# A change to a kernel

A Trainium2 kernel in Tile. Each change is traced through the code before it is run; then its result is given, and at the end why.

## The inputs

From the reference program:

~~~python
D_MODEL = 1024
BATCH = 1
SEQ = 256
DEPTH = 2
N_META = 16
BLOCK = 128
N_A_LAYERS = DEPTH // 2
N_B_LAYERS = DEPTH - N_A_LAYERS
CONV_WIDTH = 31
N_HEADS = 8
HEAD_DIM = D_MODEL // (2 * N_HEADS)
V_DIM = 2 * HEAD_DIM
ROT_DIM = HEAD_DIM // 4
ROPE_THETA = 500000.0
PEER_HEADS = 8
PEER_KEYS = 128
PEER_EXPERTS = PEER_KEYS * PEER_KEYS
PEER_HALF = 128
PEER_QDIM = 2 * PEER_HALF
PEER_TOPK = 16
PEER_CHUNK = 128
EPS = 1e-6
kernel_name = "yoco_conformer_diffattn_peer"
_drawn_inputs = setup_inputs
def setup_inputs(seed: int = 0) -> dict:
    key = jax.random.key(seed)
    ks = jax.random.split(key, 32)
    D = D_MODEL
    nrm = lambda k, shape, scale: jax.random.normal(k, shape, jnp.float32) * scale
    gain = lambda k, shape: 1.0 + 0.01 * jax.random.normal(k, shape, jnp.float32)
    return {
        "x": nrm(ks[0], (BATCH, SEQ, D), 1.0),
        "meta_tokens": nrm(ks[1], (N_META, D), 1.0),
        "a_norm_g": gain(ks[2], (N_A_LAYERS, D)),
        "a_pw1_w": nrm(ks[3], (N_A_LAYERS, D, 2 * D), D ** -0.5),
        "a_pw1_b": nrm(ks[4], (N_A_LAYERS, 2 * D), 0.01),
        "a_dw_w": nrm(ks[5], (N_A_LAYERS, CONV_WIDTH, D), CONV_WIDTH ** -0.5),
        "a_dw_b": nrm(ks[6], (N_A_LAYERS, D), 0.01),
        "a_ln_g": gain(ks[7], (N_A_LAYERS, D)),
        "a_ln_b": nrm(ks[8], (N_A_LAYERS, D), 0.01),
        "a_pw2_w": nrm(ks[9], (N_A_LAYERS, D, D), D ** -0.5),
        "a_pw2_b": nrm(ks[10], (N_A_LAYERS, D), 0.01),
        "kv_norm_g": gain(ks[11], (D,)),
        "w_kv": nrm(ks[12], (D, 2 * N_HEADS * HEAD_DIM + N_HEADS * V_DIM), D ** -0.5),
        "b_norm_g": gain(ks[13], (N_B_LAYERS, D)),
        "b_wq": nrm(ks[14], (N_B_LAYERS, D, 2 * N_HEADS * HEAD_DIM), D ** -0.5),
        "b_lambda_q1": nrm(ks[15], (N_B_LAYERS, HEAD_DIM), 0.1),
        "b_lambda_k1": nrm(ks[16], (N_B_LAYERS, HEAD_DIM), 0.1),
        "b_lambda_q2": nrm(ks[17], (N_B_LAYERS, HEAD_DIM), 0.1),
        "b_lambda_k2": nrm(ks[18], (N_B_LAYERS, HEAD_DIM), 0.1),
        "b_subln_g": gain(ks[19], (N_B_LAYERS, V_DIM)),
        "b_wo": nrm(ks[20], (N_B_LAYERS, N_HEADS * V_DIM, D), D ** -0.5),
        "f_norm_g": gain(ks[21], (DEPTH, D)),
        "f_wq": nrm(ks[22], (DEPTH, D, PEER_HEADS * PEER_QDIM), D ** -0.5),
        "f_subkey1": nrm(ks[23], (DEPTH, PEER_KEYS, PEER_HALF), PEER_HALF ** -0.5),
        "f_subkey2": nrm(ks[24], (DEPTH, PEER_KEYS, PEER_HALF), PEER_HALF ** -0.5),
        "f_u": nrm(ks[25], (DEPTH, PEER_EXPERTS, D), D ** -0.5),
        "f_v": nrm(ks[26], (DEPTH, PEER_EXPERTS, D), D ** -0.5),
        "final_norm_g": gain(ks[27], (D,)),
    }
def setup_inputs(seed=0):
    import zlib
    import numpy as np
    out = dict(_drawn_inputs(seed))
    spreads = {}
    factors = {'a_norm_g': 8.0,
     'a_pw1_b': 5.938,
     'a_dw_b': 2.875,
     'a_ln_g': 6.556,
     'a_ln_b': 6.433,
     'a_pw2_b': 3.569,
     'kv_norm_g': 8.0,
     'b_norm_g': 8.0,
     'b_lambda_k2': 4.131,
     'b_subln_g': 8.0,
     'f_norm_g': 8.0,
     'f_wq': 3.056,
     'f_subkey1': 3.121,
     'f_subkey2': 3.115,
     'f_u': 3.423,
     'f_v': 3.048,
     'final_norm_g': 6.238}
    for name, (base, spread) in spreads.items():
        noise = np.random.default_rng([zlib.crc32(name.encode()), seed]).standard_normal(out[name].shape)
        drawn = base * np.exp(spread * noise) if base else spread * noise
        out[name] = __import__('jax').numpy.asarray(drawn.astype(out[name].dtype))
    for name, factor in factors.items():
        out[name] = (out[name] * factor).astype(out[name].dtype)
    return out
~~~

## The kernel

This version passes the check below. Parts that the changes do not touch are left out, as marked.

~~~python
import math
from contextlib import ExitStack
import numpy as np
import concourse.bass as bass
import concourse.tile as tile
from concourse import mybir
F32 = mybir.dt.float32
F32R = mybir.dt.float32r
I32 = mybir.dt.int32
U32 = mybir.dt.uint32
AF = mybir.ActivationFunctionType
ALU = mybir.AluOpType
AX = mybir.AxisListType
P = 128
D = 1024
ND = D // P
M = 16
N = 256
T = M + N
CW = 31
# ... lines 21 to 23 left out
VECS = ["a_norm", "dw_b", "ln_g", "ln_b", "pw2_b", "kv_norm", "b_norm", "f_norm0", "f_norm1",
        "pw1_ba", "pw1_bg"]
VI = {n: i for i, n in enumerate(VECS)}
C_IDENT, C_IOTA, C_FOLD = 0, 128, 256
# ... lines 28 to 41 stand in the diff
    c = np.zeros((P, CW_TOT), np.float32)
    c[:, C_IDENT:C_IDENT + P] = np.eye(P, dtype=np.float32)
    c[:, C_IOTA:C_IOTA + P] = np.arange(P, dtype=np.float32)[None]
    for p in range(P):
# ... lines 46 to 52 left out
    ct = np.ones((P, T), np.float32)
    st = np.zeros((P, T), np.float32)
    for comp in range(2):
        for half in range(2):
            b = comp * 64 + half * 8
            ct[b:b + 8] = cos.T
# ... lines 59 to 66 stand in the diff
    V, S, PE, SY, GP = nc.vector, nc.scalar, nc.tensor, nc.sync, nc.gpsimd
    PSUM = bass.MemoryType.PSUM
    root = ExitStack()
    def pool(st, name, bufs, side="left", space=None):
        kw = dict(name=name, bufs=bufs)
        if space is not None:
            kw["space"] = space
        else:
            kw["side"] = side
# ... lines 76 to 82 stand in the diff
    rawp = pool(stc, "raw", 3, "right")
    hlp = pool(stc, "hl", 5, "right")
    hT = cp.tile([P, ND, T], F32, name="hT")
    vec = cp.tile([P, len(VECS), ND], F32, name="vec")
# ... lines 87 to 93 left out
    ident = cst[:, C_IDENT:C_IDENT + P]
    iota = cst[:, C_IOTA:C_IOTA + P]
    fold = cst[:, C_FOLD:C_FOLD + M]
    def vcol(name, dt):
        return vec[:, VI[name], dt:dt + 1]
    def bank():
        return psp.tile([P, 512], F32, name="mm", bufs=4)
    def half_pair():
        return [psp.tile([P, 512], F32, name="acc", bufs=2) for _ in range(2)]
    H = ND // 2
# ... lines 104 to 106 left out
        def __init__(self, src, n, quick=False):
# ... lines 108 to 134 left out
        def fetch(self):
            if self.at < len(self.blocks):
                w = wpool.tile([P, ND, P], F32, name="w")
                SY.dma_start(out=w, in_=self.blocks[self.at])
                self.held.append(w)
                self.at += 1
# ... lines 141 to 153 left out
    def mm24(out, parts, xh, xl, c0, n, halves=(0, 1)):
# ... lines 155 to 161 left out
    def rsqrt(wk, ps_ap, n, scale, tag="", then=None):
# ... lines 163 to 165 left out
        V.tensor_scalar(out=v, in0=ps_ap, scalar1=scale, scalar2=EPS, op0=ALU.mult, op1=ALU.add)
# ... lines 167 to 169 left out
        V.reciprocal(out=r, in_=s)
        V.tensor_tensor(out=s, in0=r, in1=r, op=ALU.mult)
        V.scalar_tensor_tensor(out=s, in0=s, scalar=-0.5, in1=v, op0=ALU.mult, op1=ALU.mult)
        V.scalar_tensor_tensor(out=r, in0=s, scalar=1.5, in1=r, op0=ALU.add, op1=ALU.mult)
        return r
    def pair(src, d, n):
        s0 = keep.tile([P, T], F32, name="sa", bufs=4)[:, 0:n]
        s1 = keep.tile([P, T], F32, name="sb", bufs=2)[:, 0:n]
        S.activation(s0, src(d), AF.Square)
        S.activation(s1, src(d + 1), AF.Square)
# ... lines 180 to 192 stand in the diff
        return r
    def spread_rows(rt, chunks, n):
        tp = bank()
        for j, (c, w) in enumerate(chunks):
            PE.matmul(tp[:, c:c + w], lhsT=rt[0:w, j:j + 1].to_broadcast([w, P]), rhs=ident[0:w, 0:w],
                      start=True, stop=True)
        return tp[:, 0:n]
    def mm8(out, w, x, c0, n):
        for j in range(ND):
            PE.matmul(out, lhsT=w[:, j, :], rhs=x[:, j, c0:c0 + n], start=(j == 0), stop=(j == ND - 1))
    def split_x(src, hi, lo):
        S.activation(hi, src, AF.Copy)
        V.tensor_tensor(out=lo, in0=src, in1=hi.bitcast(F32), op=ALU.subtract)
    def gain_split(gname, xh, xl, c0, n):
        for d in range(ND):
            S.activation(xh[:, d, :], hT[:, d, c0:c0 + n], AF.Copy, scale=vcol(gname, d))
            V.scalar_tensor_tensor(out=xl[:, d, :], in0=hT[:, d, c0:c0 + n], scalar=vcol(gname, d),
                                   in1=xh[:, d, :].bitcast(F32), op0=ALU.mult, op1=ALU.subtract)
# ... lines 211 to 254 stand in the diff
        dw = lp.tile([P, ND, CW], F32, name="dw")
        SY.dma_start(out=dw, in_=a["dw"])
        xh = lp.tile([P, ND, T], F32R, name="xh")
        xl = lp.tile([P, ND, T], F32R, name="xl")
        gain_split("a_norm", xh, xl, 0, T)
# ... lines 260 to 266 stand in the diff
                rstd = up.tile([P, T], F32, name="rbc", bufs=1)
                S.activation(rstd, spread_rows(stat(sqs, ALL, "c", then=AF.Sigmoid), ALL, T), AF.Copy)
                box["r"] = rstd
            rstd = box["r"]
# ... lines 271 to 278 left out
            u = up.tile([P, CW - 1 + T], F32, name="u", bufs=LAG + 2)
            V.memset(u[:, 0:CW - 1], 0.0)
            V.tensor_tensor(out=u[:, CW - 1:], in0=acc[:, :T], in1=rstd, op=ALU.mult)
            V.scalar_tensor_tensor(out=u[:, CW - 1:], in0=u[:, CW - 1:], scalar=vcol("pw1_ba", i),
# ... lines 283 to 365 stand in the diff
        def constants():
            SY.dma_start(out=mask, in_=a["cst"][:, C_MASK:C_MASK + P])
# ... lines 368 to 382 stand in the diff
        def gained(gname, c0, n, x):
            for d in range(ND):
                S.activation(x[:, d, :], hT[:, d, c0:c0 + n], AF.Copy, scale=vcol(gname, d))
        def inputs(*widths):
            x = wk.tile([P, ND * T], F32, name="xin", bufs=1)
            r, c = [], 0
            for n in widths:
# ... lines 390 to 416 stand in the diff
            pu = wk.tile([P, M], U32, name="pu")
            scr = wk.tile([P, M * M], F32, name="scr2", bufs=1)
            top16(cand.rearrange("p a b -> p (a b)"), ts, pu, scr)
            return ts, pu
        def resolve(pu, idx, out):
            ru = wk.tile([P, 2, M], U32, name="ru")
            V.tensor_scalar(out=ru[:, 0], in0=pu, scalar1=4, scalar2=None, op0=ALU.logical_shift_right)
            V.tensor_scalar(out=ru[:, 1], in0=pu, scalar1=15, scalar2=None, op0=ALU.bitwise_and)
            rf = wk.tile([P, 2, M], F32, name="rf")
            V.tensor_copy(rf, ru)
            xf = wk.tile([P, 2, M], F32, name="xf")
            V.tensor_copy(xf, idx)
            oh = wk.tile([P, 2 * M, M], F32, name="oh", bufs=1)
            V.tensor_tensor(out=oh, in0=rf.rearrange("p a b -> p (a b)").unsqueeze(2).to_broadcast([P, 2 * M, M]),
                            in1=iota[:, 0:M].unsqueeze(1).to_broadcast([P, 2 * M, M]), op=ALU.is_equal)
            oh4 = oh.rearrange("p (h k) r -> p h k r", h=2)
            V.tensor_tensor(out=oh4, in0=oh4, in1=xf.unsqueeze(2).to_broadcast([P, 2, M, M]), op=ALU.mult)
            ev = wk.tile([P, 2, M], F32, name="ev")
            V.tensor_reduce(out=ev, in_=oh4, axis=AX.X, op=ALU.add)
            V.scalar_tensor_tensor(out=ev[:, 0], in0=ev[:, 0], scalar=128.0, in1=ev[:, 1], op0=ALU.mult, op1=ALU.add)
            V.tensor_copy(out, ev[:, 0])
        def gates(ts, rts, g):
            sm = wk.tile([P, 1], F32, name="sm")
            V.tensor_scalar(out=g, in0=ts, scalar1=ts[:, 0:1], scalar2=None, op0=ALU.subtract)
            S.activation(g, g, AF.Exp, scale=rts, accum_out=sm)
# ... lines 442 to 475 stand in the diff
            for half in range(2):
                mps = bank()
                for h in range(8):
                    PE.matmul(mps[:, 0:P], lhsT=zz[:, half, h, :], rhs=sk[:, 0, half, :],
                              start=(h == 0), stop=(h == 7))
                scr = wk.tile([P, P], F32, name="scr")
                top16(mps[:, 0:P], mvals[:, half], midx[:, half], scr)
                yield
            tv, pu = candidates(mvals[:, 0], mvals[:, 1])
# ... lines 485 to 488 left out
            chosen[0, 2, 0] = (meidx, mgate)
            yield
        class Phase:
            def __init__(self, layer, t, heads):
                self.layer, self.t, self.heads = layer, t, heads
# ... lines 494 to 502 stand in the diff
                    c0, n = cols(self.t)
                    for d in range(ND):
                        PE.matmul(self.acc[d // H][:, (d % H) * P:(d % H + 1) * P], lhsT=hT[:, d, c0:c0 + n],
                                  rhs=ident, start=(d % H == 0), stop=False, skip_group_check=True)
            def end(self):
                self.done = True
# ... lines 509 to 515 stand in the diff
                  (1, 0): Phase(1, 0, 8), (1, 1): Phase(1, 1, 8)}
        class Group:
            def __init__(self, layer, t, h):
                self.ph, self.h = phases[layer, t], h
# ... lines 520 to 534 stand in the diff
                S.activation(d, d, AF.Gelu, scale=self.ph.rt)
            def weigh(self, k):
# ... lines 537 to 543 stand in the diff
                    self.ph.sums()
                first = fresh and self.layer == 0
                last = k == M - 1 and self.h == self.ph.heads - 1
                out = self.ph.acc
# ... lines 548 to 552 left out
                    g = wk.tile([P, P], F32, name="dg", bufs=4)
                    S.activation(g, ident, AF.Copy, scale=w)
                for half in range(2):
                    PE.matmul(out[half], lhsT=g, rhs=r[:, half * 512:(half + 1) * 512], start=first, stop=last,
                              skip_group_check=self.layer == 1)
                if last:
                    self.ph.end()
        def wait(layer, t):
            while not phases[layer, t].done:
                yield True
        def fold_meta():
            mo = phases[0, 2].row
            tp = bank()
# ... lines 566 to 569 left out
        def fold_rows(t):
            c0, n = cols(t)
            row = phases[0, t].row
            for half in range(2):
                tp = bank()
                for j in range(H):
                    d = half * H + j
                    PE.transpose(tp[:, j * P:(j + 1) * P], row[:, d * P:(d + 1) * P], ident)
                h_ = hT[:, half * H:(half + 1) * H, c0:c0 + n]
                V.tensor_tensor(out=h_, in0=tp.rearrange("p (d m) -> p d m", d=H), in1=h_, op=ALU.add)
# ... lines 580 to 591 stand in the diff
            V.tensor_tensor(out=lpr, in0=lv[:, :, 0], in1=lv[:, :, 1], op=ALU.mult)
            lps = bank()
            PE.matmul(lps[:, 0:2], lhsT=one1[0:64, :].to_broadcast([64, P]), rhs=lpr, start=True, stop=True)
            S.activation(lam, lps[:, 0:2], AF.Exp)
            V.scalar_tensor_tensor(out=lam[:, 0:1], in0=lam[:, 0:1], scalar=LAM_INIT, in1=lam[:, 1:2],
                                   op0=ALU.add, op1=ALU.subtract)
            V.tensor_scalar(out=subg, in0=subg, scalar1=1.0 - LAM_INIT, scalar2=None, op0=ALU.mult)
        def attention(t):
# ... lines 600 to 606 stand in the diff
            rt = stat(squares(lambda d: hT[:, d, c0:c0 + n], n), chunks, "a%d" % t)
            yield
# ... lines 609 to 617 stand in the diff
            yield
            gained("b_norm", q0_, P, xb)
            yield
            if t == 0:
                box["kT"] = lp.tile([P, 8, T], F32, name="zk")
            kT = box["kT"]
            if t == 0:
# ... lines 625 to 632 stand in the diff
                for h in range(h0, h0 + m):
                    V.tensor_scalar(out=osb[:, h], in0=osb[:, h], scalar1=r[:, h - h0:h - h0 + 1], scalar2=None,
                                    op0=ALU.mult)
                    tp = bank()
                    PE.transpose(tp[:, 0:P], osb[:, h], ident)
# ... lines 638 to 640 left out
            for h in range(8):
                acc = bank()
                mm8(acc[:, :n], weights.get(), xk, 0, n)
                rotate(acc, n, rope[:, 0, c0:c0 + n], rope[:, 1, c0:c0 + n], kT[:, h, c0:c0 + n])
                yield
# ... lines 646 to 652 stand in the diff
                mx = wk.tile([P, 2], F32, name="mx")
                scs = []
                for c in range(2):
                    sc = bank()
                    PE.matmul(sc[:, 0:nk], lhsT=qT[c * 64:(c + 1) * 64, :], rhs=kT[c * 64:(c + 1) * 64, h, 0:nk],
                              start=True, stop=True)
                    scs.append(sc)
                for c in range(2):
                    sc = scs[c]
# ... lines 662 to 670 stand in the diff
                acc = bank()
                if t == 0:
                    mm8(acc[:, :n], w, xk, 0, n)
                    vt = wk.tile([P, n], F32, name="vt", bufs=1)
                    S.activation(vt, acc[:, :n], AF.Copy)
                    tp = bank()
# ... lines 677 to 691 left out
                at = wk.tile([P, 3, P], F32, name="at", bufs=1)
# ... lines 693 to 703 left out
                sq = wk.tile([P, P], F32, name="osq", bufs=1)
# ... lines 705 to 707 left out
            for b in range(ND):
                acc = bank()
# ... lines 710 to 712 left out
        def ready_layer1(t):
            c0, n = cols(t)
            ph = phases[1, t]
            rt = stat(squares(lambda d: hT[:, d, c0:c0 + n], n), [(0, P)], "f%d" % t)
            ph.rt = rt[:, 0:1]
            yield
# ... lines 719 to 725 stand in the diff
        def final(t):
# ... lines 727 to 740 stand in the diff
                                       op0=ALU.mult, op1=ALU.mult)
                SY.dma_start(out=out_ap[t * P:(t + 1) * P, k * 512:(k + 1) * 512], in_=y)
# ... lines 743 to 778 stand in the diff
            tp = bank()
# ... lines 780 to 786 stand in the diff
            lambdas()
            yield from wait(0, 0)
            yield from fold_rows(0)
            yield from wait(0, 2)
            fold_meta()
            yield
            yield from attention(0)
            yield from ready_layer1(0)
            yield from wait(0, 1)
# ... lines 796 to 802 stand in the diff
        order = [(0, 0, h) for h in range(8)]
        bg = background()
        order.insert(META_AT, (0, 2, 0))
        order += [(l, t, h) for l, t in ((0, 1), (1, 0), (1, 1)) for h in range(8)]
        credit, left, slots = 0.0, True, []
        total = M * len(order)
        for s in range(total + SUB + VLAG):
            if s < total:
                if s % M == 0:
                    key = order[s // M]
                    while key not in chosen:
                        assert not next(bg), key
                    cur = Group(*key)
                    if cur.ph.xps is None:
# ... lines 817 to 826 stand in the diff
                while left and credit >= 1.0:
                    credit -= 1.0
                    said = next(bg, 0)
                    left = said != 0
# ... lines 831 to 838 left out
            if s % SUB == SUB - 1 and s < total:
                cur.gelu(s % M - SUB + 1)
        for _ in bg:
            pass
# ... lines 843 to 851 stand in the diff
def pcols(v):
    return v.reshape(-1, P).T
def pack_inputs(i):
    i = {k: np.asarray(v) for k, v in i.items()}
# ... lines 856 to 863 left out
    sk = np.stack([i["f_subkey1"], i["f_subkey2"]], axis=1).transpose(0, 3, 1, 2)
    r = {
# ... lines 866 to 869 left out
        "pw1": pack_blocks(pw1),
        "pw2": pack_blocks(i["a_pw2_w"][0]),
        "wkvq": np.stack([pack_blocks(wkv[:, :D]), pack_blocks(i["b_wq"][0]), pack_blocks(wkv[:, D:])],
                         axis=1).reshape(3 * ND, P, ND, P),
# ... lines 874 to 883 stand in the diff
        "subg": i["b_subln_g"][0].reshape(P, 1),
    }
    return {k: np.ascontiguousarray(v) for k, v in r.items()}
# ... lines 887 to 899 left out
~~~

## The check

Each version is built for the chip and then run in the instruction-level simulator with its race detector on. The run must end, and the outputs must be finite and agree with the reference within bounds. A version can fail by a data race, a semaphore race, a deadlock, NaN or inf, wrong values, a read of memory that it has not written, or a refusal by the build. The simulator fills memory that was never written with NaN and refuses most reads of bytes that still belong to an earlier tile. Tile gives a tile its slot at its first write; tiles of one tag take their slots in the order in which the code first writes them, while other ready work may be reordered; a deadlock over slots is found when the kernel is built.

## Change 1, to the kernel above

~~~diff
--- before.py
+++ after.py
@@ -28,14 +28,16 @@
 C_LOW = 272
 C_MASK = C_LOW
 C_ROPE = C_MASK + 128
-CW_TOT = C_ROPE + 4 * T
-PE_TAPS = 13
-LAG = 3
-NU = 9
-NV = 12
+CW_TOT = C_ROPE + 2 * T
+JOINT_TAPS = 14
+FIRST_TAPS = 16
+REST_TAPS = 12
+LATE = (5, 6, 7)
+LAG = 2
+NR = 10
 NW = 5
-VLAG = 2
-SUB = 4
+VLAG = 1
+SUB = 2
 META_AT = 8
 RATE = {(0, 0): 1.15, (0, 1): 1.1, (1, 0): 1.2, (1, 1): 0.3}
 def shape_consts():
@@ -59,8 +61,6 @@
             st[b:b + 8] = sin.T if half else -sin.T
     c[:, C_ROPE:C_ROPE + T] = ct
     c[:, C_ROPE + T:C_ROPE + 2 * T] = st
-    c[:, C_ROPE + 2 * T:C_ROPE + 3 * T] = ct * np.float32(0.125)
-    c[:, C_ROPE + 3 * T:C_ROPE + 4 * T] = st * np.float32(0.125)
     return c
 def build(tc, a, out_ap):
     nc = tc.nc
@@ -76,7 +76,7 @@
         return st.enter_context(tc.tile_pool(**kw))
     cp = pool(root, "consts", 1)
     wpool = pool(root, "w", NW)
-    vrp = pool(root, "vr", NV)
+    rp = pool(root, "rows", NR)
     keep = pool(root, "keep", 1)
     psp = pool(root, "pst", 1, space=PSUM)
     stc = ExitStack()
@@ -180,13 +180,13 @@
         V.tensor_tensor(out=s0, in0=s0, in1=s1, op=ALU.add)
         return s0
     def squares(src, n):
-        return [pair(src, d, n) for d in range(0, ND, 2)]
+        return (pair(src, d, n) for d in range(0, ND, 2))
     def stat(sq, chunks, tag, then=None):
         tp = bank()
         for i, x in enumerate(sq):
             for j, (c, w) in enumerate(chunks):
                 PE.matmul(tp[:, j:j + 1], lhsT=x[:, c:c + P], rhs=one1, start=(i == 0 and j == 0),
-                          stop=(i == len(sq) - 1), skip_group_check=True)
+                          stop=(i == H - 1), skip_group_check=True)
         n = len(chunks)
         r = keep.tile([P, n], F32, name="st" + tag)
         V.tensor_copy(r, rsqrt(keep, tp[:, 0:n], n, 1.0 / D, tag="n%d" % n, then=then))
@@ -211,44 +211,63 @@
     ALL = [(0, M), (M, P), (M + P, P)]
     PART = [(0, M + P, [(0, M), (M, P)]), (M + P, P, [(0, P)])]
     cc = keep.tile([P, 3 * D], F32, name="vcc")[:, 0:ND * T].rearrange("p (d t) -> p d t", d=ND)
-    ycat = keep.tile([P, ND * T], F32, name="oo")
     meanw = keep.tile([P, 1], F32, name="meanw")
     V.memset(meanw, 1.0 / D)
+    means = {}
+    def mean_part(i, c0, n):
+        if not means:
+            means["t"] = psp.tile([P, D], F32, name="xps", bufs=1)
+        PE.matmul(means["t"][:, c0:c0 + n], lhsT=meanw.to_broadcast([P, P]), rhs=cc[:, i, c0:c0 + n],
+                  start=len(means) == 1, stop=i == ND - 1, skip_group_check=True)
+        means[i, c0] = True
     def layer_norm(part):
         c0, n, chunks = PART[part]
-        mean = bank()
-        for d in range(ND):
-            PE.matmul(mean[:, :n], lhsT=meanw.to_broadcast([P, P]), rhs=cc[:, d, c0:c0 + n], start=(d == 0),
-                      stop=(d == ND - 1))
-        yield
         def centred(d):
             x = cc[:, d, c0:c0 + n]
-            V.tensor_tensor(out=x, in0=x, in1=mean[:, :n], op=ALU.subtract)
+            V.tensor_tensor(out=x, in0=x, in1=means["t"][:, c0:c0 + n], op=ALU.subtract)
             return x
         sq = []
         for d in range(0, ND, 2):
             sq.append(pair(centred, d, n))
             yield
         rt = stat(sq, chunks, "ln%d" % part, then=AF.Silu)
+        yield
         rs = spread_rows(rt, chunks, n)
-        yield
-        y = ycat[:, ND * c0:ND * (c0 + n)].rearrange("p (d n) -> p d n", d=ND)
         for d in range(ND):
-            t = keep.tile([P, T], F32, name="sb", bufs=2)[:, 0:n]
-            V.tensor_tensor(out=t, in0=cc[:, d, c0:c0 + n], in1=rs, op=ALU.mult)
-            S.activation(y[:, d, :], t, AF.Silu, scale=vcol("ln_g", d), bias=vcol("ln_b", d))
-            yield
-        normed[part] = y
-    normed = {}
+            x = cc[:, d, c0:c0 + n]
+            V.tensor_tensor(out=x, in0=x, in1=rs, op=ALU.mult)
+            S.activation(x, x, AF.Silu, scale=vcol("ln_g", d), bias=vcol("ln_b", d))
+            if d % 4 == 3:
+                yield
     pw2 = []
-    def point(part):
+    def point(part, after=None):
         c0, n, _ = PART[part]
+        together = 3 if part == 0 else 0
+        accs = [bank() for _ in range(together)]
+        for d in range(ND if together else 0):
+            for b, acc in enumerate(accs):
+                PE.matmul(acc[:, :n], lhsT=pw2[b][:, d, :], rhs=cc[:, d, c0:c0 + n], start=(d == 0),
+                          stop=(d == ND - 1))
         for b in range(ND):
-            acc = bank()
-            mm8(acc[:, :n], pw2[b], normed[part], 0, n)
             h_ = hT[:, b, c0:c0 + n]
-            V.scalar_tensor_tensor(out=h_, in0=acc[:, :n], scalar=vcol("pw2_b", b), in1=h_, op0=ALU.add, op1=ALU.add)
-            yield
+            if b < together:
+                acc = accs[b]
+            else:
+                acc = bank()
+                if part:
+                    PE.matmul(acc[:, :n], lhsT=ident, rhs=h_, start=True, stop=False)
+                for d in range(ND):
+                    PE.matmul(acc[:, :n], lhsT=pw2[b][:, d, :], rhs=cc[:, d, c0:c0 + n],
+                              start=(d == 0 and not part), stop=(d == ND - 1))
+            if part:
+                S.activation(h_, acc[:, :n], AF.Identity, bias=vcol("pw2_b", b))
+            else:
+                V.scalar_tensor_tensor(out=h_, in0=acc[:, :n], scalar=vcol("pw2_b", b), in1=h_, op0=ALU.add,
+                                       op1=ALU.add)
+            if after is not None:
+                after(b)
+            yield
+    box = {}
     def conv():
         st = ExitStack()
         lp = pool(st, "cl", 1, "right")
@@ -260,7 +279,7 @@
         sqs = squares(lambda d: hT[:, d, :], T)
         up = pool(st, "cu", 3, "right")
         dg = pool(st, "cd", 4, "right")
-        held, us, box = {}, {}, {}
+        held, us = {}, {}
         def cb(b, acc):
             i = b // 2
             if b == 0:
@@ -283,83 +302,108 @@
                                    in1=held.pop(i), op0=ALU.add, op1=ALU.mult)
             us[i] = u
             if i >= LAG:
-                for _ in taps([i - LAG], 0, T):
-                    pass
-        diags = {}
-        def taps(tiles, c0, n, hold=False):
-            cps = {}
-            for i in tiles:
-                cps[i] = psp.tile([P, 512], F32, name="acc", bufs=2)
-                for k in range(PE_TAPS):
-                    if (i, k) in diags:
-                        g = diags.pop((i, k))
-                    else:
-                        g = dg.tile([P, P], F32, name="dk" if hold else "dg", bufs=2 * PE_TAPS if hold else 4)
-                        S.activation(g, ident, AF.Copy, scale=dw[:, i, k:k + 1])
-                        if hold:
-                            diags[i, k] = g
-                    PE.matmul(cps[i][:, :n], lhsT=g, rhs=us[i][:, c0 + k:c0 + k + n], start=(k == 0),
-                              stop=(k == PE_TAPS - 1))
-            for k in range(PE_TAPS, CW):
-                for i in tiles:
-                    y = cc[:, i, c0:c0 + n]
-                    x = us[i][:, c0 + k:c0 + k + n]
-                    if k == PE_TAPS:
-                        V.tensor_scalar(out=y, in0=x, scalar1=dw[:, i, k:k + 1], scalar2=vcol("dw_b", i),
-                                        op0=ALU.mult, op1=ALU.add)
-                    else:
-                        V.scalar_tensor_tensor(out=y, in0=x, scalar=dw[:, i, k:k + 1], in1=y,
-                                               op0=ALU.mult, op1=ALU.add)
-                    yield
-            for i in tiles:
-                y = cc[:, i, c0:c0 + n]
-                V.tensor_tensor(out=y, in0=cps[i][:, :n], in1=y, op=ALU.add)
-            yield
+                first_taps(i - LAG)
+        wide = {}
+        def build(i):
+            t = rp.tile([P, 2 * D], F32, name="row").rearrange("p (k c) -> p k c", k=FIRST_TAPS)
+            wide[i] = t
+            for k in range(FIRST_TAPS):
+                S.activation(t[:, k, :], ident, AF.Copy, scale=dw[:, i, k:k + 1])
+                yield
+        def first_taps(i):
+            late = i in LATE
+            n, m = (M + P, FIRST_TAPS) if late else (T, JOINT_TAPS)
+            cp = on_pe(i, 0, n, m)
+            for _ in on_dve(i, cp, 0, n, m):
+                pass
+            if i:
+                mean_part(i - 1, 0, M + P if i - 1 in LATE else T)
+        def on_pe(i, c0, n, m):
+            cp = psp.tile([P, 512], F32, name="acc", bufs=2)
+            for k in range(m):
+                if i in LATE:
+                    g = wide[i][:, k, :]
+                else:
+                    g = dg.tile([P, P], F32, name="dg")
+                    S.activation(g, ident, AF.Copy, scale=dw[:, i, k:k + 1])
+                PE.matmul(cp[:, :n], lhsT=g, rhs=us[i][:, c0 + k:c0 + k + n], start=(k == 0), stop=(k == m - 1))
+            return cp
+        def on_dve(i, cp, c0, n, m):
+            y = cc[:, i, c0:c0 + n]
+            for k in range(m, CW):
+                x = us[i][:, c0 + k:c0 + k + n]
+                if k == m:
+                    V.tensor_scalar(out=y, in0=x, scalar1=dw[:, i, k:k + 1], scalar2=vcol("dw_b", i),
+                                    op0=ALU.mult, op1=ALU.add)
+                else:
+                    V.scalar_tensor_tensor(out=y, in0=x, scalar=dw[:, i, k:k + 1], in1=y,
+                                           op0=ALU.mult, op1=ALU.add)
+                yield
+            V.tensor_tensor(out=y, in0=cp[:, :n], in1=y, op=ALU.add)
+            yield
+        def builds_():
+            for i in LATE:
+                yield from build(i)
+        builds = builds_()
+        next(builds)
         src = streams["pw1"]
         for b in range(src.n):
             parts = src.get()
             acc = bank()
             mm24(acc[:, :T], parts, xh, xl, 0, T)
             cb(b, acc)
+            if b >= 2:
+                for _ in range(4):
+                    next(builds, None)
             if b == 7:
                 for j in range(ND):
-                    w = vrp.tile([P, ND, P], F32, name="vrow")
+                    if j % 2 == 0:
+                        two = rp.tile([P, 2 * D], F32, name="row").rearrange("p (a d n) -> p a d n", a=2, d=ND)
+                    w = two[:, j % 2]
                     SY.dma_start(out=w, in_=a["pw2"][j])
                     pw2.append(w)
                 for _ in range(NW - 1):
                     weights.fetch()
-        for _ in taps([ND - LAG], 0, T):
-            pass
-        pair_ = [ND - 2, ND - 1]
-        for _ in taps(pair_, 0, M + P, True):
-            pass
+        for i in range(ND - LAG, ND):
+            first_taps(i)
+        mean_part(ND - 1, 0, M + P)
+        cps = {}
+        for i in LATE[:2]:
+            cps[i] = on_pe(i, M + P, P, REST_TAPS)
+        def rest():
+            for i in LATE:
+                if i not in cps:
+                    cps[i] = on_pe(i, M + P, P, REST_TAPS)
+                yield from on_dve(i, cps[i], M + P, P, REST_TAPS)
+                mean_part(i, M + P, P)
+        rest_ = rest()
+        def fill(n):
+            for _ in range(n):
+                next(rest_, None)
         ln = layer_norm(0)
-        rest = taps(pair_, M + P, P)
-        next(ln)
-        for n_ in (3, 3, 3, 3, 6, 2, 2, 2, 2, 2, 2, 2):
-            for _ in range(n_):
-                next(rest, None)
+        for n_ in (3, 3, 3, 3, 9):
             next(ln)
+            fill(n_)
         for _ in ln:
             pass
-        for _ in rest:
-            pass
-        st.close()
+        box["fill"] = fill
+        return st
     def top16(src, vals, idx, scr):
         V.max(out=vals[:, 0:8], in_=src)
         V.max_index(out=idx[:, 0:8], in_max=vals[:, 0:8], in_values=src)
         V.match_replace(out=scr, in_to_replace=vals[:, 0:8], in_values=src, imm_value=NEG)
         V.max(out=vals[:, 8:16], in_=scr)
         V.max_index(out=idx[:, 8:16], in_max=vals[:, 8:16], in_values=scr)
-    def trunk():
+    def trunk(st_conv):
+        st_conv.close()
+        stc.close()
         st = ExitStack()
         lp = pool(st, "tl", 1)
         wk = pool(st, "tw", 2)
-        urp = pool(st, "ur", NU)
         sk = lp.tile([P, 2, 2, P], F32, name="sk")
         for layer in range(2):
             SY.dma_start(out=sk[:, layer], in_=a["sk"][layer])
-        rope = lp.tile([P, 4, T], F32, name="rope")
+        rope = lp.tile([P, 2, T], F32, name="rope")
         mask = lp.tile([P, P], F32, name="mask")
         lamv = lp.tile([64, 4], F32, name="lamv")
         subg = lp.tile([P, 1], F32, name="subg")
@@ -368,15 +412,14 @@
             SY.dma_start(out=rope.rearrange("p a t -> p (a t)"), in_=a["cst"][:, C_ROPE:])
             SY.dma_start(out=lamv, in_=a["lam"])
             SY.dma_start(out=subg, in_=a["subg"])
-        eidx = [lp.tile([P, 2, 8, M], I32, name="eidx%d" % l) for l in range(2)]
-        gate = [lp.tile([P, 2, 8, M], F32, name="gate%d" % l) for l in range(2)]
+        eidx = [lp.tile([P, 2, 8, M], I32, name="eidx")] * 2
+        gate = [lp.tile([P, 2, 8, M], F32, name="gate")] * 2
         meidx = lp.tile([P, M], I32, name="meidx")
         mgate = lp.tile([P, M], F32, name="mgate")
         mrt = lp.tile([P, 1], F32, name="mrt")
         zz = lp.tile([P, 8, T], F32, name="zk").rearrange("p a b -> p (a b)")[:, 0:16 * P].rearrange(
             "p (a b c) -> p a b c", a=2, b=8)
         GP.memset(zz, 0.0)
-        box = {}
         lam = lp.tile([P, 2], F32, name="lamx")
         def cols(t):
             return M + t * P, P
@@ -390,27 +433,8 @@
                 r.append(x[:, c:c + ND * n].rearrange("p (d n) -> p d n", d=ND))
                 c += ND * n
             return r
-        def rows_of(x, c, name="xrow"):
-            r = lp.tile([P, D], F32, name="xrow", bufs=3)
-            for half in range(2):
-                tp = bank()
-                for j in range(H):
-                    src = x[:, half * H + j, c:c + P]
-                    PE.transpose(tp[:, j * P:(j + 1) * P], src, ident)
-                S.activation(r[:, half * 512:(half + 1) * 512], tp, AF.Copy)
-            return r
-        def rows_of_meta(x):
-            r = lp.tile([P, D], F32, name="xrow", bufs=3)
-            for half in range(2):
-                tp = bank()
-                for j in range(H):
-                    rep = wk.tile([P, 8, M], F32, name="rep")
-                    V.tensor_copy(rep, x[:, half * H + j, 0:M].unsqueeze(1).to_broadcast([P, 8, M]))
-                    PE.transpose(tp[:, j * P:(j + 1) * P], rep.rearrange("p a b -> p (a b)"), ident)
-                S.activation(r[:, half * 512:(half + 1) * 512], tp, AF.Copy)
-            return r
         def candidates(v1, v2):
-            cand = wk.tile([P, M, M], F32, name="cand")
+            cand = wk.tile([P, M, M], F32, name="cand", bufs=1)
             V.tensor_tensor(out=cand, in0=v1.unsqueeze(2).to_broadcast([P, M, M]),
                             in1=v2.unsqueeze(1).to_broadcast([P, M, M]), op=ALU.add)
             ts = wk.tile([P, M], F32, name="ts")
@@ -442,34 +466,41 @@
             V.reciprocal(out=sm, in_=sm)
             V.tensor_scalar(out=g, in0=g, scalar1=sm, scalar2=None, op0=ALU.mult)
         chosen = {}
+        def query(h, half, w, xq, n, off):
+            acc = bank()
+            mm8(acc[:, :n], w, xq, 0, n)
+            q = wk.tile([P, T], F32, name="qsb")[:, 0:n]
+            S.activation(q, acc[:, :n], AF.Copy)
+            if off:
+                S.activation(zz[:, half, h, h * M:(h + 1) * M], acc[:, 0:M], AF.Copy)
+            return q
+        def ranked(layer, half, q, n, vals, idxu):
+            sc = bank()
+            for i in range(n):
+                PE.matmul(sc[:, i * P:(i + 1) * P], lhsT=q[:, i * P:(i + 1) * P], rhs=sk[:, layer, half, :],
+                          start=True, stop=True)
+            for i in range(n):
+                scr = wk.tile([P, P], F32, name="scr")
+                top16(sc[:, i * P:(i + 1) * P], vals[:, i, half, :], idxu[:, i, half, :], scr)
+                yield
+        def picked(layer, h, ts, vals, idxu, rts):
+            for i, t in enumerate(ts):
+                tv, pu = candidates(vals[:, i, 0], vals[:, i, 1])
+                yield
+                resolve(pu, idxu[:, i], eidx[layer][:, t, h])
+                yield
+                gates(tv, rts[t] if layer == 0 else rts[0], gate[layer][:, t, h])
+                chosen[layer, t, h] = (eidx[layer][:, t, h], gate[layer][:, t, h])
+                yield
         def choose(layer, h, xq, n, ts, off, rts, blocks=None):
             vals = wk.tile([P, 2, 2, M], F32, name="vals")
             idxu = wk.tile([P, 2, 2, M], U32, name="idxu")
             for half in range(2):
                 w = blocks[half] if blocks else weights.get()
-                acc = bank()
-                mm8(acc[:, :n], w, xq, 0, n)
-                q = wk.tile([P, T], F32, name="qsb")[:, 0:n]
-                S.activation(q, acc[:, :n], AF.Copy)
-                if off:
-                    S.activation(zz[:, half, h, h * M:(h + 1) * M], acc[:, 0:M], AF.Copy)
-                yield
-                sc = bank()
-                for i, t in enumerate(ts):
-                    PE.matmul(sc[:, i * P:(i + 1) * P], lhsT=q[:, off + i * P:off + (i + 1) * P],
-                              rhs=sk[:, layer, half, :], start=True, stop=True)
-                for i, t in enumerate(ts):
-                    scr = wk.tile([P, P], F32, name="scr")
-                    top16(sc[:, i * P:(i + 1) * P], vals[:, i, half, :], idxu[:, i, half, :], scr)
-                    yield
-            for i, t in enumerate(ts):
-                tv, pu = candidates(vals[:, i, 0], vals[:, i, 1])
-                yield
-                resolve(pu, idxu[:, i], eidx[layer][:, t, h])
-                yield
-                gates(tv, rts[i], gate[layer][:, t, h])
-                chosen[layer, t, h] = (eidx[layer][:, t, h], gate[layer][:, t, h])
-                yield
+                q = query(h, half, w, xq, n, off)
+                yield
+                yield from ranked(layer, half, q[:, off:], len(ts), vals, idxu)
+            yield from picked(layer, h, ts, vals, idxu, rts)
         def choose_meta():
             mvals = wk.tile([P, 2, M], F32, name="mvals", bufs=1)
             midx = wk.tile([P, 2, M], U32, name="midx", bufs=1)
@@ -494,9 +525,14 @@
                 self.acc, self.xps, self.done = None, None, False
             def begin(self):
                 self.xps = psp.tile([P, D], F32, name="xps", bufs=1)
-                for half in range(2):
-                    S.activation(self.xps[:, half * 512:(half + 1) * 512],
-                                 self.xrow[:, half * 512:(half + 1) * 512], AF.Copy)
+                x, c = self.src
+                for j in range(ND):
+                    part = x[:, j, c:c + P]
+                    if self.t == 2:
+                        rep = wk.tile([P, 8, M], F32, name="rep")
+                        V.tensor_copy(rep, x[:, j, 0:M].unsqueeze(1).to_broadcast([P, 8, M]))
+                        part = rep.rearrange("p a b -> p (a b)")
+                    PE.transpose(self.xps[:, j * P:(j + 1) * P], part, ident)
             def sums(self):
                 self.acc = half_pair()
                 if self.layer == 1:
@@ -509,7 +545,7 @@
                 if (self.layer, self.t) == (1, 1):
                     return
                 n = M if self.t == 2 else P
-                self.row = vrp.tile([P, D], F32, name="vrow")[0:n]
+                self.row = rp.tile([P, 2 * D], F32, name="row")[0:n, 0:D]
                 S.activation(self.row[:, 0:512], self.acc[0][0:n], AF.Copy)
                 V.tensor_copy(self.row[:, 512:1024], self.acc[1][0:n])
         phases = {(0, 0): Phase(0, 0, 8), (0, 2): Phase(0, 2, 1), (0, 1): Phase(0, 1, 8),
@@ -520,15 +556,15 @@
                 self.layer, self.t = layer, t
                 self.e, self.g = chosen.pop((layer, t, h))
                 self.dot = wk.tile([P, M], F32, name="dot", bufs=3)
-                self.urows, self.vrows = {}, {}
-            def fetch(self, k, v):
-                r = (vrp if v else urp).tile([P, D], F32, name="vrow" if v else "urow")
-                GP.indirect_dma_start(out=r, out_offset=None, in_=a[("fv%d" if v else "fu%d") % self.layer],
+                self.rows = {}
+            def fetch(self, k):
+                r = rp.tile([P, 2 * D], F32, name="row")
+                GP.indirect_dma_start(out=r, out_offset=None, in_=a["fuv%d" % self.layer],
                                       in_offset=bass.IndirectOffsetOnAxis(ap=self.e[:, k:k + 1], axis=0))
-                (self.vrows if v else self.urows)[k] = r
+                self.rows[k] = r
             def product(self, k):
-                r = self.urows.pop(k)
-                V.scalar_tensor_tensor(out=r, in0=r, scalar=1.0, in1=self.ph.xps, op0=ALU.mult, op1=ALU.mult,
+                u = self.rows[k][:, 0:D]
+                V.scalar_tensor_tensor(out=u, in0=u, scalar=1.0, in1=self.ph.xps, op0=ALU.mult, op1=ALU.mult,
                                        accum_out=self.dot[:, k:k + 1])
             def gelu(self, k):
                 d = self.dot[:, k:k + SUB]
@@ -537,7 +573,7 @@
                 d = self.dot[:, k:k + SUB]
                 V.tensor_tensor(out=d, in0=d, in1=self.g[:, k:k + SUB], op=ALU.mult)
             def add(self, k):
-                r = self.vrows.pop(k)
+                r = self.rows.pop(k)[:, D:2 * D]
                 w = self.dot[:, k:k + 1]
                 fresh = self.ph.acc is None
                 if fresh:
@@ -580,12 +616,11 @@
                 yield
         swap = list(range(8, 16)) + list(range(8)) + list(range(16, 32))
         def rotate(acc, n, ct, st_, out):
-            t = wk.tile([P, n], F32, name="rt%d" % n)
-            r = wk.tile([P, n], F32, name="rr%d" % n)
+            t = wk.tile([P, M + P], F32, name="rt")[:, 0:n]
             V.stream_shuffle(out=t, in_=acc[:, :n], mask=swap)
-            V.tensor_tensor(out=r, in0=acc[:, :n], in1=ct, op=ALU.mult)
+            V.tensor_tensor(out=out, in0=acc[:, :n], in1=ct, op=ALU.mult)
             V.tensor_tensor(out=t, in0=t, in1=st_, op=ALU.mult)
-            V.tensor_tensor(out=out, in0=r, in1=t, op=ALU.add)
+            V.tensor_tensor(out=out, in0=out, in1=t, op=ALU.add)
         def lambdas():
             lpr = lp.tile([64, 2], F32, name="lpr")
             lv = lamv.rearrange("p (a b) -> p a b", b=2)
@@ -600,7 +635,6 @@
             q0_, _ = cols(t)
             c0 = 0 if t == 0 else q0_
             n = q0_ + P - c0
-            qo = q0_ - c0
             chunks = [(0, M), (M, P)] if t == 0 else [(0, P)]
             tok = len(chunks) - 1
             nk = q0_ + P
@@ -609,9 +643,6 @@
             rstd = spread_rows(rt, chunks, n)
             for i in range(2):
                 V.tensor_tensor(out=rope[:, i, c0:c0 + n], in0=rope[:, i, c0:c0 + n], in1=rstd, op=ALU.mult)
-            for i in range(2, 4):
-                V.tensor_tensor(out=rope[:, i, q0_:q0_ + P], in0=rope[:, i, q0_:q0_ + P], in1=rstd[:, qo:qo + P],
-                                op=ALU.mult)
             yield
             xk, xb = inputs(n, P)
             gained("kv_norm", c0, n, xk)
@@ -625,8 +656,7 @@
                 v = keep.tile([P, 3 * D], F32, name="vcc").rearrange("p (i h c) -> p i h c", i=3, h=8)
                 box["vc"] = [v[0:M, 0], v[:, 1], v[:, 2]]
             vc = box["vc"]
-            oo = keep.tile([P, ND * T], F32, name="oo")[:, 0:2 * D].rearrange("p (i h c) -> p i h c", i=2, h=8)
-            osb, oh = oo[:, 0], oo[:, 1]
+            osb = oh = wk.tile([P, 8, P], F32, name="osb", bufs=1)
             ss = wk.tile([P, 8], F32, name="ss", bufs=1)
             def subln(h0, m):
                 r = rsqrt(wk, ss[:, h0:h0 + m], m, 1.0 / P, tag="o")
@@ -646,7 +676,7 @@
                 acc = bank()
                 mm8(acc[:, :P], weights.get(), xb, 0, P)
                 qT = wk.tile([P, P], F32, name="qT")
-                rotate(acc, P, rope[:, 2, q0_:q0_ + P], rope[:, 3, q0_:q0_ + P], qT)
+                rotate(acc, P, rope[:, 0, q0_:q0_ + P], rope[:, 1, q0_:q0_ + P], qT)
                 yield
                 e = wk.tile([P, 2, T], F32, name="e", bufs=1)
                 sm = wk.tile([P, 2], F32, name="sma")
@@ -662,9 +692,9 @@
                     dg = sc[:, nk - P:nk]
                     V.tensor_tensor(out=dg, in0=dg, in1=mask, op=ALU.min)
                     V.tensor_reduce(out=mx[:, c:c + 1], in_=sc[:, 0:nk], axis=AX.X, op=ALU.max)
-                V.tensor_scalar(out=mx, in0=mx, scalar1=-1.0, scalar2=None, op0=ALU.mult)
+                V.tensor_scalar(out=mx, in0=mx, scalar1=-0.125, scalar2=None, op0=ALU.mult)
                 for c in range(2):
-                    S.activation(e[:, c, 0:nk], scs[c][:, 0:nk], AF.Exp, bias=mx[:, c:c + 1],
+                    S.activation(e[:, c, 0:nk], scs[c][:, 0:nk], AF.Exp, bias=mx[:, c:c + 1], scale=0.125,
                                  accum_out=sm[:, c:c + 1])
                 yield
                 w = weights.get()
@@ -719,7 +749,7 @@
             xq, = inputs(n)
             gained("f_norm1", c0, n, xq)
             yield
-            ph.xrow = rows_of(xq, 0)
+            ph.src = (xq, 0)
             yield
             for h in range(8):
                 yield from choose(1, h, xq, n, [t], 0, [ph.rt])
@@ -727,14 +757,14 @@
             c0, n = cols(t)
             src = phases[1, t].acc if t else [phases[1, t].row[:, k * 512:(k + 1) * 512] for k in range(2)]
             ss = wk.tile([P, 2], F32, name="fss", bufs=1)
-            x = vrp.tile([P, D], F32, name="vrow")
+            xo = rp.tile([P, 2 * D], F32, name="row")
+            x, o = xo[:, 0:D], xo[:, D:2 * D]
             for k in range(2):
                 S.activation(x[:, k * 512:(k + 1) * 512], src[k], AF.Square, accum_out=ss[:, k:k + 1])
             s1 = wk.tile([P, 1], F32, name="fs1", bufs=1)
             V.tensor_tensor(out=s1, in0=ss[:, 0:1], in1=ss[:, 1:2], op=ALU.add)
             r = rsqrt(wk, s1, 1, 1.0 / D, tag="f")
             yield
-            o = vrp.tile([P, D], F32, name="vrow")
             for k in range(2):
                 y = o[:, k * 512:(k + 1) * 512]
                 V.scalar_tensor_tensor(out=y, in0=src[k], scalar=r, in1=box["grow"][:, k * 512:(k + 1) * 512],
@@ -743,36 +773,59 @@
             yield
         xq0, = inputs(T)
         rts0 = [None, None]
+        def gain(part, d):
+            c0, n, _ = PART[part]
+            S.activation(xq0[:, d, c0:c0 + n], hT[:, d, c0:c0 + n], AF.Copy, scale=vcol("f_norm0", d))
         def take(part):
             c0, n, chunks = PART[part]
-            gained("f_norm0", c0, n, xq0[:, :, c0:c0 + n])
             rt = stat(squares(lambda d: hT[:, d, c0:c0 + n], n), chunks, "f%d" % part)
             rts0[part] = phases[0, part].rt = rt[:, len(chunks) - 1:len(chunks)]
             return rt
-        def alone(h, part, blocks):
-            c0, n, chunks = PART[part]
-            return choose(0, h, xq0[:, :, c0:c0 + n], n, [part], n - P, [rts0[part]], blocks)
+        c0, n, _ = PART[0]
+        xa = xq0[:, :, 0:n]
         first = [[weights.get(), weights.get()] for _ in range(2)]
+        fill = box["fill"]
         ln = layer_norm(1)
-        for _ in point(0):
-            next(ln, None)
-            next(ln, None)
+        for b, _ in enumerate(point(0, lambda b: gain(0, b))):
+            fill(10)
+            if b >= 4:
+                next(ln)
+        one = choose(0, 0, xa, n, [0], M, rts0, first[0])
+        for _ in range(5):
+            next(one)
         rt0 = take(0)
-        for _ in alone(0, 0, first[0]):
+        phases[0, 0].src = (xq0, M)
+        phases[0, 0].begin()
+        for _ in one:
             pass
-        phases[0, 0].xrow = rows_of(xq0, M)
         for _ in ln:
             pass
         def background():
-            yield from alone(1, 0, first[1])
-            yield from point(1)
+            for b, _ in enumerate(point(1, lambda b: gain(1, b))):
+                if b % 2:
+                    yield
+            yield from choose(0, 1, xa, n, [0], M, rts0, first[1])
             take(1)
-            yield
-            phases[0, 1].xrow = rows_of(xq0, M + P)
-            yield
+            phases[0, 1].src = (xq0, M + P)
+            yield
+            later = []
             for h in range(2):
-                yield from alone(h, 1, first[h])
-            phases[0, 2].xrow = rows_of_meta(xq0)
+                for half in range(2):
+                    acc = bank()
+                    mm8(acc[:, :P], first[h][half], xq0[:, :, M + P:], 0, P)
+                    q = wk.tile([P, P], F32, name="qlate", bufs=4)
+                    S.activation(q, acc[:, :P], AF.Copy)
+                    later.append(q)
+                    yield
+            yield from choose(0, 2, xq0, T, [0, 1], M, rts0)
+            for h in range(2):
+                vals = wk.tile([P, 2, 2, M], F32, name="vals")
+                idxu = wk.tile([P, 2, 2, M], U32, name="idxu")
+                for half in range(2):
+                    yield from ranked(0, half, later[2 * h + half], 1, vals, idxu)
+                yield from picked(0, h, [1], vals, idxu, rts0)
+            yield from choose(0, 3, xq0, T, [0, 1], M, rts0)
+            phases[0, 2].src = (xq0, 0)
             phases[0, 2].rt = mrt
             rep = wk.tile([P, 8, M], F32, name="rep")[0:M]
             V.tensor_copy(rep, ident[0:M, 0:M].unsqueeze(1).to_broadcast([M, 8, M]))
@@ -780,7 +833,7 @@
             PE.matmul(tp[:, 0:1], lhsT=rep.rearrange("p a b -> p (a b)"), rhs=rt0[0:M, 0:1], start=True, stop=True)
             V.tensor_copy(mrt, tp[:, 0:1])
             yield
-            for h in range(2, 8):
+            for h in range(4, 8):
                 yield from choose(0, h, xq0, T, [0, 1], M, rts0)
             constants()
             yield from choose_meta()
@@ -796,7 +849,7 @@
             yield from fold_rows(1)
             yield from attention(1)
             yield from ready_layer1(1)
-            box["grow"] = lp.tile([P, D], F32, name="xrow", bufs=3)
+            box["grow"] = lp.tile([P, 8, T], F32, name="zk").rearrange("p a b -> p (a b)")[:, 0:D]
             SY.dma_start(out=box["grow"], in_=a["fg"].to_broadcast([P, D]))
             yield from wait(1, 0)
             yield from final(0)
@@ -817,10 +870,7 @@
                         cur.ph.begin()
                     rate = RATE[cur.layer, min(cur.t, 1)]
                 slots.append((cur, s % M))
-                cur.fetch(s % M, False)
-            if SUB <= s < total + SUB:
-                g, k = slots[s - SUB]
-                g.fetch(k, True)
+                cur.fetch(s % M)
             if s < total:
                 cur.product(s % M)
                 credit += rate
@@ -843,9 +893,7 @@
         for _ in final(1):
             pass
         st.close()
-    conv()
-    stc.close()
-    trunk()
+    trunk(conv())
     root.close()
 def pack_blocks(w):
     return w.reshape(ND, P, -1, P).transpose(2, 1, 0, 3)
@@ -874,10 +922,8 @@
         "wo": pack_blocks(i["b_wo"][0]),
         "fwq": np.stack([pack_blocks(i["f_wq"][l]) for l in range(2)]),
         "sk": sk,
-        "fu0": i["f_u"][0],
-        "fu1": i["f_u"][1],
-        "fv0": i["f_v"][0],
-        "fv1": i["f_v"][1],
+        "fuv0": np.concatenate([i["f_u"][0], i["f_v"][0]], axis=1),
+        "fuv1": np.concatenate([i["f_u"][1], i["f_v"][1]], axis=1),
         "fg": i["final_norm_g"].reshape(1, D),
         "lam": np.stack([i["b_lambda_q1"][0], i["b_lambda_k1"][0], i["b_lambda_q2"][0],
                          i["b_lambda_k2"][0]], axis=1),
~~~

### Trace

1. Hunks in order.
- Constants: `CW_TOT` loses 2T, new tap counts, `LATE`, LAG 2, NR 10, VLAG 1, SUB 2.
- Two scaled rope tables dropped.
- Pool `vrp` becomes `rp` (10 slots of 2·D fp32).
- `squares` becomes a generator; `stop=(i == H - 1)`.
- `ycat` removed; `mean_part` accumulates in PSUM tag `xps`; `layer_norm` works in place on `cc`; `point` rewritten; `box` moves out.
- `sqs` unchanged; local `box` gone.
- `taps` split into `build`, `first_taps`, `on_pe`, `on_dve`, `rest`; `pw2` in tag `row`; `conv` returns `st` unclosed with `box["fill"]`.
- `trunk` begins with `st_conv.close()`, `stc.close()`; `urp` gone; `rope` is [P,2,T].
- `eidx`, `gate` shared by both layers.
- `rows_of*` removed; `cand` bufs 1.
- `choose` split into `query`, `ranked`, `picked`.
- `begin` transposes into `xps`; `row`, `fetch`, `product`, `add` use tag `row`.
- `rotate` in place; scale 0.125 moves into the Exp; `osb = oh`.
- `ph.src`; `final` uses one `row`; trunk prologue and `background` reordered; `grow` in tag `zk`.
- Second fetch removed; `trunk(conv())`; `fuv` inputs.

2. How far does `rest_` get inside `conv`? `on_dve` with m = 12 yields for k = 12..30 (19) plus once after the final add: 20 yields per tile, 60 for tiles 5, 6, 7. The loop `for n_ in (3, 3, 3, 3, 9)` calls `fill` for 21 steps. Steps 1–20 finish tile 5. Step 21 issues `mean_part(5, M+P, P)` and the k = 12 tap of tile 6. That leaves 39 yields, the `on_pe(7, ...)` call and two `mean_part` calls untraced when `conv` returns.

3. Where do they get traced? In `trunk`, `fill(10)` runs once per trip of `point(0, ...)`, 8 trips, 80 steps. Trips b = 0..3 give 40 steps: 39 yields and one that issues `mean_part(7, ...)`. `next(ln)` starts at b = 4, so the mean is complete in trace order before `centred` reads it. The count is consistent.

4. Which tiles do those steps read? `x = us[i][:, c0 + k:c0 + k + n]` and `scalar1=dw[:, i, k:k + 1]` on VectorE; `rhs=us[i][...]` on TensorE in `on_pe(7, ...)`. `u = up.tile(...)` with `up = pool(st, "cu", 3, "right")`; `dw = lp.tile(...)` with `lp = pool(st, "cl", 1, "right")`. Both pools sit on `conv`'s `st`, entered by `st.enter_context(tc.tile_pool(**kw))`.

5. Are the pools still open then? The first line of `trunk(st_conv)` is `st_conv.close()`, and `trunk(conv())` passes that same `st`. `fill = box["fill"]` and every `fill(10)` come after it. So reads of `us[6]`, `us[7]` and `dw` are traced after their pools have exited. The old code ran `for _ in rest: pass` before `st.close()`. The Trainium skill does not say what the builder does with a tile used after its pool exits. What the code shows: `cu` and `cl` are on the right side; the trunk pools `tl` and `tw` are on the left. `xin` (8.5 KiB), `rope`, `zk` (8.5 KiB) and the `wk` tags are written into free space. Whether they reach the freed bytes depends on the total.

6. Space per partition in `conv`: `rows` 10 × 8 KiB = 80 KiB, `w` 5 × 4 = 20, `hT` 8.5, `vcc` 12, `sa`/`sb` about 6.5, `xh`+`xl` 17, `u` 4 × 1.2 = 4.7, `dg` 2, plus `raw` and `hl`, whose sizes are left out. The trunk adds about 17 KiB for `zk`/`xin` and the `wk` tags on a base near 130 KiB. The total cannot be formed, so an overlap with `cu` is neither shown nor excluded. Closing both stacks at the head of `trunk` frees them before the remaining taps. Tile's releases depend on all accessors of a tile, which would order reuse after the late reads if those reads are accepted.

7. Do four `u` slots suffice? `bufs=LAG + 2` = 4. u[i] for i ≤ 4 is released after `first_taps(i)`, traced at i+2. u5, u6, u7 are held to the end, u7 written while u4 is done (`first_taps(4)` traced at i = 6). At most u4..u7 are live. Four slots hold it.

8. Tag `row` in `conv`. `next(builds)` allocates wide5; four steps per b from b = 2: step 17 (b = 5) starts wide6, step 33 (b = 9) wide7, 48 done by b = 13. `first_taps(5)` runs at i = 7, b ≥ 14. With four `pw2` pairs that is 7 of 10 live. Shape: 2048/16 = 128 columns per k. The `pw2` pairs are held until the `point(1)` trace, which now opens `background`; the remaining slots cycle with a lag of SUB + VLAG = 3 rows, so fetches do not block on them.

9. PSUM in `mean_part`. `start=len(means) == 1` is true only for tile 0, columns 0:272 of bank 0 of `xps`. Later matmuls add on written columns. Tiles 5–7 add 0:144, then 144:272 later. Each column receives eight terms. Reading columns 0:144 mid-group is allowed by the Trainium skill, "PSUM — Partial Sum Buffer", when synchronised. Banks: `mm` 4 + `acc` 2 + `xps` 2 = 8.

10. Slot cycle on `xps` (bufs 1): `phases[0, 0].begin()` needs `means["t"]` released; its last readers are the four `centred` pairs at b = 4..7, all traced earlier. On `acc`: cps5 and cps6 hold both slots, cps7 follows the release of cps5 at step 20. On `mm`: in `point(0)`, three `accs` plus `rs` of `layer_norm(0)`; `rs` is consumed by the VectorE multiplies that feed those matmuls, and is written first. Four slots, no cycle.

11. `ln` of part 1 yields at b = 4..7 after each pair; `sq` holds four `sa` slots until `stat`, which is traced only in `for _ in ln: pass`, after `take(0)`. `take(0)` calls `squares`, each `pair` taking `keep.tile(..., name="sa", bufs=4)`. Are slots free? All four are held by `sq`. Their reader, the `stat` matmul of `ln1`, is traced later but its inputs are ready; it needs a `bank()` of tag `mm`. That `tp` is first written after the `tp` of `take(0)`, since tiles of one tag are first written in code order. The `take(0)` `tp` is first written by `lhsT=x[:, c:c + P]`, x = its first `s0`, which needs an `sa` slot.

12. Is there a fifth `next(ln)`? The loop is `if b >= 4: next(ln)` for b = 4, 5, 6, 7: four calls, four yields inside `for d in range(0, ND, 2)`. `one` does not advance `ln`. So `stat(sq, ...)` is not traced before `take(0)`. The cycle: `s0` of `take(0)` waits for an `sa` release; the release waits for the `ln1` `stat` matmul; its `mm` tile waits behind the `take(0)` `tp`; that first write waits for `s0`. No printed line frees an `sa` slot. In the old code `next(ln)` ran 16 times and passed `stat`.

13. Remaining places. `osb = oh`: line 638 onward is left out. Scale: exp(0.125·s − 0.125·max) matches the old tables, and `rope[:, 0:2]` already carries rstd. `picked` uses `rts[t]` on `rts0` in layer 0, `rts[0]` in layer 1; `next(one)` five times stops after `candidates` (2+2+1 yields), before `gates` needs `rts0[0]`. `grow` in `zk` follows the last read of `kT`.

14. Weighing. The slot cycle of steps 11–12 is certain on every schedule and is found at build. The use of closed pools (step 5) comes earlier in the trace, but its effect rests on builder behaviour not shown; it could be a refusal. The forecast is a deadlock over the `sa` and `mm` slots.

Verdict before the run: it deadlocks (chance of passing: 12 in 100).

### Result

The version deadlocked.

~~~text
DeadlockException: Deadlock detected!
Tile w_1419 (needed by I-1420, InstDMACopy from kernel.py::138) is waiting for a slot of tag 'w' (without tag= or offset=, a tile's tag is its name) of pool 'w' (bufs=5); all of that tag's slots are held by w_1417, w_644, w_646, w_648, w_650.
Tile rep_4158 (needed by I-4159, InstTensorCopy from kernel.py::533) is waiting for a slot of tag 'rep' (without tag= or offset=, a tile's tag is its name) of pool 'tw' (bufs=2); all of that tag's slots are held by rep_2764, rep_4155.
Tile sa_1648 (needed by I-1650, InstActivation from kernel.py::178) is waiting for a slot of tag 'sa' (without tag= or offset=, a tile's tag is its name) of pool 'keep' (bufs=4); all of that tag's slots are held by sa_1534, sa_1552, sa_1570, sa_1588.
Tile sb_1663 (needed by I-1665, InstActivation from kernel.py::179) is waiting for a slot of tag 'sb' (without tag= or offset=, a tile's tag is its name) of pool 'keep' (bufs=2); all of that tag's slots are held by sb_1649, sb_1656.
Tile xps_4154 (needed by I-4157, InstMatmult from kernel.py::535) is waiting for a slot of tag 'xps' (without tag= or offset=, a tile's tag is its name) of pool 'pst' (bufs=1); all of that tag's slots are held by xps_1687.
Tile row_1918 (needed by I-1921, InstDMACopy from kernel.py::562) is waiting for a slot of tag 'row' (without tag= or offset=, a tile's tag is its name) of pool 'rows' (bufs=10); all of that tag's slots are held by row_1751, row_1780, row_1810, row_1840, row_1876, row_1900, row_632, row_635, row_638, row_641.
If the tiles on a line above must be live at the same time, raise bufs= for their tag or give some of them another tag.
  line 941, in kernel: with tile.TileContext(nc) as tc:
~~~

## Trying a fix

Steps 11 and 12 found it: sa_1648 is the first square of `take(0)`, and sa_1534 to sa_1588 are the four squares of `layer_norm(1)`. A fifth `next(ln)` before `take(0)` must trace the `stat` that reads and frees them; the other lines wait downstream.

~~~diff
--- before.py
+++ after.py
@@ -794,4 +794,5 @@
         for _ in range(5):
             next(one)
+        next(ln)
         rt0 = take(0)
         phases[0, 0].src = (xq0, M)
~~~

The fifth `next(ln)` traces `stat` for part 1 first, so its bank precedes that of `take(0)` and its matmuls free all four `sa` slots. The taps are complete by then, and `stat` allocates only short-lived scratch plus its own result tag. The main remaining risk is the late use of `us` and `dw` after their pools closed, which the deadlock may have hidden; left-out lines add a little more. Chance of passing: 83 in 100.

The patched version passed the check.

The run confirms that `stat` for part 1, traced before `take(0)`, ends the deadlock, and that the late reads of `us` and `dw` are accepted by the check; on a chip it was not run. The patch cures the fault for the check and gives up none of the change. What `rsqrt` allocates rests partly on left-out lines.

## Why change 1 failed

The deciding rule is the check's own: tiles of one tag are first written in the order in which the code writes them. A tile's reader that takes a slot of another tag therefore cannot overtake an earlier claimant of that tag, even when its inputs are ready. The passing kernel had the same `bufs=4` for `sa`; its loop over `point(0)` called `next(ln, None)` twice per trip and so passed `stat` before `take(0)`.

On a chip. The build stops while the instructions are being ordered, so no program exists and nothing reaches a chip.

The trace in hindsight. The forecast was right, and steps 11 and 12 decided it.

Step 8 did not hold in this run at "the remaining slots cycle with a lag of SUB + VLAG = 3 rows, so fetches do not block on them": a fetch did wait for a slot of `row`. That wait likely follows from the `sa` stall, since `gelu` needs the `ph.rt` that `take(0)` makes and `add` comes after it. The patched version keeps the ten slots and the same lag, so the step is not refuted for a version without the stall. The lag also rested on left-out lines.

The doubt of steps 5 and 14 is settled for the check: the build reached scheduling, and the patched version keeps those late reads and passes. Steps 6 and 13 rested on left-out lines.

To carry over. When a change alters how many times a generator is advanced before other code, count the tiles it leaves live per tag against `bufs`. Where the next allocation of that tag finds no free slot, check that the readers of the live tiles do not wait for that allocation in any way, for example through data or through the first-write order of another tag. Tracing those readers first is one way to make sure.
